# A change to a kernel

A Trainium2 kernel in Tile for eight cores. Each change is traced through the code before it is run; then its result is given, and at the end why.

## The inputs

From the reference program:

~~~python
D_MODEL = 1024
BATCH = 1
SEQ = 512
DEPTH = 2
N_A = DEPTH // 2
N_B = DEPTH - N_A
N_HEADS = 16
HEAD_DIM = D_MODEL // N_HEADS
D_FF = 2816
CONV_WIDTH = 31
Q_BLOCK = 128
RMS_EPS = 1e-6
LN_EPS = 1e-5
HALF_STEP = 0.5
kernel_name = "conformer_conv_stickbreaking_yoco"
_drawn_inputs = setup_float32
def setup_float32(seed: int = 0) -> dict:
    key = jax.random.key(0)
    ks = jax.random.split(key, 32)
    f32 = jnp.float32
    def w(k, shape, fan_in):
        return jax.random.normal(k, shape, f32) * (fan_in ** -0.5)
    def gain(k, shape):
        return 1.0 + 0.02 * jax.random.normal(k, shape, f32)
    def bias(k, shape):
        return 0.01 * jax.random.normal(k, shape, f32)
    D, F = D_MODEL, D_FF
    return {
        "x": jax.random.normal(ks[0], (BATCH, SEQ, D), f32),
        "ffn1_norm": gain(ks[1], (DEPTH, D)),
        "ffn1_w_gate": w(ks[2], (DEPTH, D, F), D),
        "ffn1_w_up": w(ks[3], (DEPTH, D, F), D),
        "ffn1_w_down": w(ks[4], (DEPTH, F, D), F),
        "mix_norm": gain(ks[5], (DEPTH, D)),
        "ffn2_norm": gain(ks[6], (DEPTH, D)),
        "ffn2_w_gate": w(ks[7], (DEPTH, D, F), D),
        "ffn2_w_up": w(ks[8], (DEPTH, D, F), D),
        "ffn2_w_down": w(ks[9], (DEPTH, F, D), F),
        "conv_w_pw1": w(ks[10], (N_A, D, 2 * D), D),
        "conv_b_pw1": bias(ks[11], (N_A, 2 * D)),
        "conv_w_dw": w(ks[12], (N_A, CONV_WIDTH, D), CONV_WIDTH),
        "conv_b_dw": bias(ks[13], (N_A, D)),
        "conv_ln_g": gain(ks[14], (N_A, D)),
        "conv_ln_b": bias(ks[15], (N_A, D)),
        "conv_w_pw2": w(ks[16], (N_A, D, D), D),
        "conv_b_pw2": bias(ks[17], (N_A, D)),
        "kv_norm": gain(ks[18], (D,)),
        "w_kv": w(ks[19], (D, 2 * D), D),
        "attn_w_q": w(ks[20], (N_B, D, D), D),
        "attn_w_o": w(ks[21], (N_B, D, D), D),
        "final_norm": gain(ks[22], (D,)),
    }
def setup_float32(seed=0):
    import zlib
    import numpy as np
    out = dict(_drawn_inputs(seed))
    spreads = {}
    factors = {'ffn1_norm': 4.834,
     'mix_norm': 4.086,
     'ffn2_norm': 5.833,
     'conv_b_pw1': 23.042,
     'conv_b_dw': 17.168,
     'conv_ln_g': 15.023,
     'conv_ln_b': 28.951,
     'conv_b_pw2': 20.68,
     'kv_norm': 17.689,
     'final_norm': 7.973}
    for name, (base, spread) in spreads.items():
        noise = np.random.default_rng([zlib.crc32(name.encode()), seed]).standard_normal(out[name].shape)
        drawn = base * np.exp(spread * noise) if base else spread * noise
        out[name] = __import__('jax').numpy.asarray(drawn.astype(out[name].dtype))
    for name, factor in factors.items():
        out[name] = (out[name] * factor).astype(out[name].dtype)
    return out
def setup_inputs():
    return {k: jnp.asarray(v).astype(jnp.bfloat16) for k, v in setup_float32(0).items()}
~~~

## The kernel

This version passes the check below.

~~~python
from concourse import mybir
import concourse.bass as bass
from concourse.masks import make_identity
W8 = ("core_a", "core_b", "hbm")
D = 1024
F = 352
HS = 1.0 / 16
G8 = [list(range(8))]
MT = [(0, 128), (128, 128), (256, 96)]
NP = 4
T = 512 // NP
STEP = 5.0
OT = T // 8
RMAGIC = 0x5F300000
RC2, RC1, RC0 = 0.4464016710382207, 3.111162578418036, 4.351400408252145
def input_shard_spec():
    s = {}
    for n in ("ffn1", "ffn2"):
        s[n + "_w_gate"] = (None, None, W8)
        s[n + "_w_up"] = (None, None, W8)
        s[n + "_w_down"] = (None, W8, None)
    s["conv_w_dw"] = (None, None, W8)
    s["conv_b_dw"] = (None, W8)
    s["conv_w_pw2"] = (None, None, W8)
    s["conv_b_pw2"] = (None, W8)
    s["attn_w_q"] = (None, None, W8)
    s["attn_w_o"] = (None, None, W8)
    return s
class Op:
    __slots__ = ("eng", "cost", "deps", "fn", "pool", "rel", "lat", "rank", "succ", "start", "end", "idx", "left", "bias", "off")
class Plan:
    def __init__(self, limits):
        self.ops, self.limits, self.off = [], limits, 0.0
    def add(self, eng, cost, deps, fn, pool=None, rel=(), lat=0.13, bias=0.0):
        o = Op()
        o.eng, o.cost, o.fn, o.lat, o.bias = eng, cost, fn, lat, bias
        o.rel = [r if isinstance(r, tuple) else (r, r.pool[0]) for r in rel]
        o.pool = pool.split() if pool else []
        o.deps = [d for d in deps if d is not None]
        o.succ, o.idx, o.off = [], len(self.ops), self.off
        self.ops.append(o)
        return o
    def order(self):
        for o in self.ops:
            for d in o.deps:
                d.succ.append(o)
        for o in reversed(self.ops):
            o.rank = o.bias + o.cost + max([o.lat + s.rank for s in o.succ], default=0.0)
            o.left = len(o.deps)
        free = {}
        alloc = {p: [] for p in self.limits}
        held = {}
        cand = [o for o in self.ops if o.left == 0]
        ready = {o.idx: 0.0 for o in cand}
        done = []
        while cand:
            best, bt = None, None
            ests = []
            for o in cand:
                e = max(ready[o.idx], free.get(o.eng, 0.0))
                for p in o.pool:
                    a = alloc[p]
                    k = len(a) - self.limits[p]
                    if k >= 0:
                        e = 1e9 if a[k] is None else max(e, a[k] + 0.13)
                if e >= 1e8:
                    continue
                ests.append((e, o))
            t0 = min(e for e, _ in ests)
            best = max((x for x in ests if x[0] <= t0 + 0.12), key=lambda x: (x[1].rank + x[1].off, -x[1].idx))
            e, o = best
            o.start, o.end = e, e + o.cost
            free[o.eng] = o.end
            for p in o.pool:
                held[o.idx, p] = len(alloc[p])
                alloc[p].append(None)
            for r, p in o.rel:
                alloc[p][held[r.idx, p]] = o.end
            cand.remove(o)
            done.append(o)
            for s in o.succ:
                s.left -= 1
                if s.left == 0:
                    ready[s.idx] = max(d.end + d.lat for d in s.deps)
                    cand.append(s)
        assert len(done) == len(self.ops)
        return sorted(done, key=lambda o: o.start)
def kernel(tc, ins, outs):
    nc = tc.nc
    bf = mybir.dt.bfloat16
    f32 = mybir.dt.float32
    fp = mybir.dt.float16
    i32 = mybir.dt.int32
    A = mybir.AluOpType
    AF = mybir.ActivationFunctionType
    SYNC = mybir.DependencyInfo(mybir.DependencyClass.Sync, mybir.DependencyReason.DATA)
    dve, act, pe, pool, sp = nc.vector, nc.scalar, nc.tensor, nc.gpsimd, nc.sync
    P = Plan({"mm": 4, "st": 2, "po": 2, "att": 3})
    R = range(NP)
    with (
        tc.sbuf_pool(name="w", bufs=1) as wp,
        tc.sbuf_pool(name="sb", bufs=1) as sb,
        tc.sbuf_pool(name="at", bufs=3) as ap_,
        tc.psum_pool(name="mm", bufs=4) as pmm,
        tc.psum_pool(name="st", bufs=2) as pst,
        tc.psum_pool(name="po", bufs=2) as ppo,
        tc.manual_schedule(),
    ):
        pid = sp.partition_id()
        last_pe = [None]
        def PE(cost, deps, fn, **kw):
            def go():
                last_pe[0] = fn()
            return P.add("PE", cost, deps, go, **kw)
        def DVE(cost, deps, fn, **kw):
            return P.add("DVE", cost, deps, fn, **kw)
        def ACT(cost, deps, fn, **kw):
            return P.add("ACT", cost, deps, fn, **kw)
        def POOL(cost, deps, fn, **kw):
            return P.add("POOL", cost, deps, fn, **kw)
        def pec(n, k):
            return k * max(n * 0.000513, 0.027)
        def ac(n):
            return 0.05 + n * 0.00084
        def dc(n):
            return 0.067 + n * 0.00104
        xt = wp.tile([NP * OT, D], bf, name="xt")
        vec0 = wp.tile([16, 128], bf, name="vec0")
        vec1 = wp.tile([106, 128], bf, name="vec1")
        vT0 = wp.tile([128, 16], f32, name="vT0")
        vT1 = wp.tile([128, 106], f32, name="vT1")
        ident = wp.tile([128, 128], bf, name="ident")
        ident16 = wp.tile([128, 128], fp, name="ident16")
        ones = wp.tile([128, 128], bf, name="ones")
        epsl = wp.tile([1, 128], f32, name="epsl")
        epsr = {e: wp.tile([1, OT], f32, name=f"epsr{i}") for i, e in enumerate((1e-6, 1e-5))}
        mneg = wp.tile([128, 128], bf, name="mneg")
        hbg = wp.tile([128, 1], f32, name="hbg")
        junk = wp.tile([128, 1], f32, name="junk")
        diag = wp.tile([128, 31, 128], bf, name="diag")
        xo = [wp.tile([128, 8, OT], f32, name=f"xo{q}") for q in R]
        hc = wp.tile([128, 30 + 512], fp, name="hc")
        kT = wp.tile([128, 512], fp, name="kT")
        vv = wp.tile([128, NP, 128], fp, name="vv")
        wpa = wp.tile([128, 8, 128], bf, name="wpa")
        wpg = wp.tile([128, 8, 128], bf, name="wpg")
        wp2 = wp.tile([128, 8, 128], bf, name="wp2")
        wk = wp.tile([128, 8, 128], bf, name="wk")
        wv = wp.tile([128, 8, 128], bf, name="wv")
        wq = wp.tile([128, 8, 128], bf, name="wq")
        wo = wp.tile([128, 8, 128], bf, name="wo")
        ags = [[wp.tile([128, 8, T * 8 // 8], fp, name=f"ag{q}_{i}") for i in range(3)] for q in R]
        rss = [[wp.tile([128, 8, T], fp, name=f"rs{q}_{i}") for i in range(2)] for q in R]
        a2s = [[wp.tile([128, 8, OT], fp, name=f"a2{q}_{i}") for i in range(3)] for q in R]
        fin = [wp.tile([128, 8, T], bf, name=f"fin{q}") for q in R]
        def consts():
            dve.memset(ones[:], 1.0)
            dve.memset(epsl[:], 1.0)
            for e in epsr:
                dve.memset(epsr[e][:], D * e)
            dve.memset(vec1[:], 0.0)
            dve.memset(hc[:, 0:30], 0.0)
            dve.memset(mneg[:], 0.0)
        o_c = DVE(0.5, [], consts)
        def load(cost, dst, src, eng=None, paced=True, lat=1.7, deps=()):
            def go():
                dma = (eng or sp).dma_start(out=dst, in_=src)
                if paced and last_pe[0] is not None:
                    tc.add_manual_dep(dma.ins, last_pe[0].ins.name, SYNC, reason="pace weight loads")
            return P.add("DMA", cost, deps, go, lat=lat)
        FW, FL = {}, {}
        for key, n, l in (("a0", "ffn1", 0), ("b0", "ffn2", 0), ("a1", "ffn1", 1), ("b1", "ffn2", 1)):
            FW[key] = (
                wp.tile([128, 8, F], bf, name=f"wg{key}"),
                wp.tile([128, 8, F], bf, name=f"wu{key}"),
                wp.tile([128, 3, D], bf, name=f"wd{key}"),
            )
        def ffn_loads(key, n, l):
            wg, wu, wd = FW[key]
            g = ins[n + "_w_gate"][l].rearrange("(c p) f -> p c f", p=128)
            u = ins[n + "_w_up"][l].rearrange("(c p) f -> p c f", p=128)
            d = ins[n + "_w_down"][l]
            og = [load(1.07, wg[:, c : c + 4, :], g[:, c : c + 4, :]) for c in (0, 4)]
            ou = [load(1.07, wu[:, c : c + 4, :], u[:, c : c + 4, :]) for c in (0, 4)]
            od = [load(0.78, wd[0:m, k, :], d[o : o + m, :]) for k, (o, m) in enumerate(MT)]
            FL[key] = (og, ou, od)
        l_x = []
        for q in R:
            l_x.append(
                load(0.1, xt[OT * q : OT * q + OT, :], ins["x"][0, bass.ds(pid * OT + T * q, OT), :], paced=False, lat=3.0)
            )
        l_v0 = load(0.03, vec0[:], ins["ffn1_norm"].rearrange("l (c f) -> (l c) f", f=128), eng=act, paced=False)
        ffn_loads("a0", "ffn1", 0)
        VC = {("ffn1_norm", 0): (vT0, 0), ("ffn1_norm", 1): (vT0, 8)}
        l_v1 = []
        row = 0
        def vload(rows, src, dst=None):
            nonlocal row
            dst = vec1[row : row + rows, :] if dst is None else dst
            l_v1.append(load(0.05, dst, src, paced=False, deps=[o_c]))
            row += rows
            return row - rows
        for n in ("mix_norm", "ffn2_norm"):
            r = vload(16, ins[n].rearrange("l (c f) -> (l c) f", f=128))
            VC[n, 0], VC[n, 1] = (vT1, r), (vT1, r + 8)
        for n in ("kv_norm", "final_norm"):
            VC[n] = (vT1, vload(8, ins[n].rearrange("(c f) -> c f", f=128)))
        for n in ("conv_ln_g", "conv_ln_b"):
            VC[n] = (vT1, vload(8, ins[n][0].rearrange("(c f) -> c f", f=128)))
        c_pw1 = vload(
            2,
            ins["conv_b_pw1"][0].rearrange("(w r f) -> w r f", w=2, r=8)[:, bass.ds(pid, 1), :],
            dst=vec1[row : row + 2, :].unsqueeze(1),
        )
        c_bdw = vload(1, ins["conv_b_dw"][:, :])
        c_bp2 = vload(1, ins["conv_b_pw2"][:, :])
        c_dw = vload(31, ins["conv_w_dw"][0])
        assert row <= 106
        w_pw1 = ins["conv_w_pw1"][0].rearrange("(c p) f -> p c f", p=128)
        l_pa = load(1.46, wpa[:], w_pw1[:, :, bass.ds(pid * 128, 128)])
        l_pg = load(1.46, wpg[:], w_pw1[:, :, bass.ds(pid * 128 + 1024, 128)])
        l_p2 = load(1.46, wp2[:], ins["conv_w_pw2"][0].rearrange("(c p) f -> p c f", p=128))
        ffn_loads("b0", "ffn2", 0)
        w_kv = ins["w_kv"].rearrange("(c p) f -> p c f", p=128)
        l_k = load(1.46, wk[:], w_kv[:, :, bass.ds(pid * 128, 128)])
        l_vw = load(1.46, wv[:], w_kv[:, :, bass.ds(pid * 128 + 1024, 128)])
        ffn_loads("a1", "ffn1", 1)
        l_q = load(1.46, wq[:], ins["attn_w_q"][0].rearrange("(c p) f -> p c f", p=128))
        l_o = load(1.46, wo[:], ins["attn_w_o"][0].rearrange("(c p) f -> p c f", p=128))
        ffn_loads("b1", "ffn2", 1)
        o_id = POOL(0.7, [], lambda: make_identity(nc, ident[:]))
        o_i16 = DVE(0.1, [o_id], lambda: dve.tensor_copy(ident16[:], ident[:]))
        o_tab = ACT(1.4, [o_c], lambda: act.activation(junk[:], ones[:, 0:1], AF.Silu), bias=100.0)
        o_neg = POOL(
            0.3,
            [o_c],
            lambda: pool.affine_select(
                out=mneg[:],
                in_=mneg[:],
                pattern=[[-1, 128]],
                compare_op=A.is_gt,
                fill=-1e30,
                base=0,
                channel_multiplier=1,
            ),
        )
        H = {}
        def tv(vec, vT, n, key):
            def go():
                H[key] = pst.tile([128, n], bf, name="st")
                return pe.transpose(H[key][:], vec[:], ident[0:n, 0:n])
            return go
        o_t0 = PE(0.1, [o_id, l_v0], tv(vec0, vT0, 16, "v0"), pool="st")
        o_v0 = DVE(0.1, [o_t0], lambda: dve.tensor_copy(vT0[:], H["v0"][:]), rel=[o_t0])
        o_t1 = PE(0.1, [o_id] + l_v1, tv(vec1, vT1, 106, "v1"), pool="st")
        o_v1 = DVE(0.2, [o_t1], lambda: dve.tensor_copy(vT1[:], H["v1"][:]), rel=[o_t1])
        o_hb = DVE(0.07, [o_v1], lambda: dve.tensor_scalar(hbg[:], vT1[:, c_pw1 + 1 : c_pw1 + 2], 0.5, None, A.mult))
        o_dg = []
        for k in range(31):
            def go(k=k):
                eng.tensor_scalar(diag[:, k, :], ident[:], vT1[:, c_dw + k : c_dw + k + 1], None, A.mult)
            eng = dve
            o_dg.append(DVE(0.16, [o_v1, o_id], go))
        def go():
            ps = H["x"] = pst.tile([128, 8, NP * OT], bf, name="st")
            for c in range(8):
                i = pe.transpose(ps[:, c, :], xt[:, c * 128 : c * 128 + 128], ident[0 : NP * OT, 0 : NP * OT])
            return i
        o_xt = PE(0.8, [o_id] + l_x, go, pool="st")
        o_x = []
        for q in R:
            def go(q=q):
                dve.tensor_copy(xo[q][:], H["x"][:, :, OT * q : OT * q + OT])
            o_x.append(DVE(0.2, [o_xt], go, rel=[o_xt] if q == NP - 1 else ()))
        NS = 72
        with tc.collective(
            replica_groups=G8,
            shared_outs=[t[:] for q in R for t in ags[q] + rss[q] + a2s[q] + [fin[q]]],
            sems=NS,
        ) as cc:
            sems = list(cc.sems)
            agn, rsn, a2n = [0] * NP, [0] * NP, [0] * NP
            def exchange(dst, srcf, wire, deps, **kw):
                def go():
                    s = sems.pop(0)
                    inc = cc.remote_dma_broadcast_einops(dst, srcf(), remote_sem=s, **kw)
                    cc.wait_inc(s, inc, acquire=[dst])
                o = POOL(0.06, deps, go, lat=0.35)
                return P.add("DMA", wire, [o], lambda: None, lat=0.25)
            def ring(bufs, cnt, q):
                b = bufs[q][cnt[q] % len(bufs[q])]
                cnt[q] += 1
                return b
            def allgather(q, srcf, deps):
                dst = ring(ags, agn, q)
                return dst, exchange(dst[:], srcf, 0.73, deps, repeat="R p f -> S p R f")
            def alltoall(q, srcf, deps):
                dst = ring(a2s, a2n, q)
                return dst, exchange(dst[:], srcf, 0.1, deps, rearrange="R p S f -> S p R f")
            def bc_t(ap):
                return ap.unsqueeze(1).to_broadcast([128, 8, OT])
            def gain(col):
                t, c = col
                return t[:, c : c + 8].unsqueeze(2).to_broadcast([128, 8, OT])
            def gdep(col):
                return o_v0 if col[0] is vT0 else o_v1
            def colsum(srcf, deps, key, eps=None):
                def go():
                    ps = H[key] = pst.tile([128, OT], f32, name="st")
                    src = srcf()
                    for c in range(8):
                        i = pe.matmul(
                            ps[:], lhsT=ones[:], rhs=src[:, c, :], start=(c == 0), stop=(c == 7 and eps is None)
                        )
                    if eps is not None:
                        i = pe.matmul(ps[:], lhsT=epsl[:], rhs=epsr[eps][:], start=False, stop=True)
                    return i
                return PE(0.3, deps + [o_c], go, pool="st")
            def rsqrt(key, o, q):
                def a():
                    H["y0", q] = sb.tile([128, OT], f32, name=f"y0{q}")
                    dve.tensor_scalar(
                        H["y0", q][:].bitcast(i32), H[key][:].bitcast(i32), -0.5, float(RMAGIC), A.mult, A.add
                    )
                def b():
                    H["yt", q] = sb.tile([128, OT], f32, name=f"yt{q}")
                    dve.tensor_tensor(H["yt", q][:], H["y0", q][:], H["y0", q][:], A.mult)
                def c():
                    dve.tensor_tensor(H["yt", q][:], H["yt", q][:], H[key][:], A.mult)
                def d():
                    H["yb", q] = sb.tile([128, OT], f32, name=f"yb{q}")
                    dve.scalar_tensor_tensor(H["yb", q][:], H["yt", q][:], RC1, H["yt", q][:], A.subtract, A.mult)
                def e():
                    t = H[key + "y"] = sb.tile([128, OT], f32, name=f"yy{q}")
                    dve.scalar_tensor_tensor(t[:], H["yb", q][:], RC0, H["y0", q][:], A.add, A.mult)
                p = o
                for i, f in enumerate((a, b, c, d, e)):
                    p = DVE(0.1, [p], f, rel=[o] if i == 2 else ())
                return p
            RK = RC2 * 32.0
            def rstd(q, o_xo, tag):
                def go():
                    H["sq", q] = sb.tile([128, 8, OT], bf, name=f"sq{q}")
                    act.activation(H["sq", q][:], xo[q][:], AF.Square)
                o = ACT(ac(T), [o_xo], go)
                o = colsum(lambda: H["sq", q], [o], tag, 1e-6)
                return rsqrt(tag, o, q)
            def scaled(q, tag, col, o_xo, o_y, dt=fp, nm="u"):
                def g():
                    H["xg", nm, q] = sb.tile([128, 8, OT], f32, name=f"xg{nm}{q}")
                    pool.tensor_tensor(H["xg", nm, q][:], xo[q][:], gain(col), A.mult)
                og = POOL(0.3, [o_xo, gdep(col)], g)
                def go():
                    H[nm, q] = sb.tile([128, 8, OT], dt, name=f"{nm}{q}")
                    dve.scalar_tensor_tensor(
                        H[nm, q][:], H["xg", nm, q][:], RK, bc_t(H[tag + "y"][:]), A.mult, A.mult
                    )
                return DVE(dc(T), [og, o_y], go)
            def flat(t):
                return t[:].rearrange("p c t -> p (c t)")
            def norm_gather(q, col, o_xo, tag):
                oy = rstd(q, o_xo, tag)
                ou = scaled(q, tag, col, o_xo, oy)
                dst, o = allgather(q, lambda: flat(H["u", q]), [ou])
                return dst[:].rearrange("p r (c t) -> p r c t", c=8), o
            def ffn(q, key, u, o_u):
                wg, wu, wd = FW[key]
                og, ou, od = FL[key]
                o_h = []
                for k, (o, m) in enumerate(MT):
                    def mm(half, w, k=k, o=o, m=m):
                        def go():
                            if half == 0:
                                H["gu", q, k] = pmm.tile([128, 2, T], f32, name="mm")
                            ps = H["gu", q, k]
                            for c in range(8):
                                i = pe.matmul(
                                    ps[0:m, half, :],
                                    lhsT=w[:, c, o : o + m],
                                    rhs=u[:, :, c, :],
                                    start=(c == 0),
                                    stop=(c == 7),
                                )
                            return i
                        return go
                    o_g = PE(pec(T, 8), [o_u] + og, mm(0, wg), pool="mm", lat=0.1)
                    o_p = PE(pec(T, 8), [o_u, o_g] + ou, mm(1, wu), lat=0.1)
                    def silu(k=k, m=m):
                        H["sg", q, k] = sb.tile([128, T], f32, name=f"sg{q}{k % 2}")
                        act.activation(H["sg", q, k][0:m, :], H["gu", q, k][0:m, 0, :], AF.Silu)
                    def mul(k=k, m=m):
                        if k == 0:
                            H["hT", q] = sb.tile([128, 3, T], fp, name=f"hT{q}")
                        dve.scalar_tensor_tensor(
                            H["hT", q][0:m, k, :],
                            H["sg", q, k][0:m, :],
                            HS,
                            H["gu", q, k][0:m, 1, :],
                            A.mult,
                            A.mult,
                        )
                    o_s = ACT(ac(T), [o_g], silu)
                    o_h.append(DVE(dc(T), [o_s, o_p] + o_h[-1:], mul, rel=[o_g]))
                ev = []
                for jp in range(2):
                    def down(jp=jp):
                        ps = H["dn", q, jp] = pmm.tile([128, 4, T], f32, name="mm")
                        for j4 in range(4):
                            j = 4 * jp + j4
                            for k, (o, m) in enumerate(MT):
                                i = pe.matmul(
                                    ps[:, j4, :],
                                    lhsT=wd[0:m, k, j * 128 : j * 128 + 128],
                                    rhs=H["hT", q][0:m, k, :],
                                    start=(k == 0),
                                    stop=(k == 2),
                                )
                        return i
                    o_d = PE(pec(T, 12), o_h + od, down, pool="mm", lat=0.1)
                    def evac(eng, lo, hi, jp=jp):
                        def go():
                            if ("snd", q, key) not in H:
                                H["snd", q, key] = sb.tile([128, 8, 8, OT], fp, name=f"send{q}")
                            dst = H["snd", q, key][:, :, 4 * jp + lo : 4 * jp + hi, :].rearrange("p s j t -> p j s t")
                            src = H["dn", q, jp][:, lo:hi, :].rearrange("p j (s t) -> p j s t", s=8)
                            if eng is act:
                                act.activation(dst, src, AF.Copy)
                            else:
                                dve.tensor_copy(dst, src)
                        return go
                    if jp == 0:
                        ev.append(ACT(ac(4 * T), [o_d], evac(act, 0, 4), rel=[o_d]))
                    else:
                        e0 = ACT(ac(2 * T), [o_d], evac(act, 0, 2))
                        ev += [e0, DVE(dc(2 * T), [o_d, e0], evac(dve, 2, 4), rel=[o_d])]
                        e0 = ev[-1]
                        e0.deps.remove(ev[-2])
                rb = ring(rss, rsn, q)
                o_rs = exchange(
                    rb[:],
                    lambda: H["snd", q, key][:].rearrange("p s j t -> p s (j t)"),
                    0.73,
                    ev,
                    rearrange="R p S f -> S p R f",
                )
                def f1():
                    H["l1", q] = sb.tile([128, 4, T], fp, name=f"l1{q}")
                    dve.tensor_tensor(H["l1", q][:], rb[:, 0:4, :], rb[:, 4:8, :], A.add)
                def f2():
                    H["l2", q] = sb.tile([128, 2, T], fp, name=f"l2{q}")
                    dve.tensor_tensor(H["l2", q][:], H["l1", q][:, 0:2, :], H["l1", q][:, 2:4, :], A.add)
                def f3(i):
                    def go():
                        xf = flat(xo[q])
                        dve.scalar_tensor_tensor(xf, H["l2", q][:, i, :], 0.5 / HS, xf, A.mult, A.add)
                    return go
                o = DVE(0.33, [o_rs], f1)
                o = DVE(0.2, [o], f2)
                o = DVE(dc(T), [o], f3(0))
                return DVE(dc(T), [o], f3(1))
            def proj(ps, w, u):
                for c in range(8):
                    i = pe.matmul(ps, lhsT=w[:, c, :], rhs=u(c), start=(c == 0), stop=(c == 7))
                return i
            o_hc = []
            def conv(q, o_xo):
                u, o_u = norm_gather(q, VC["mix_norm", 0], o_xo, f"m{q}")
                def pa():
                    H["cv", q] = pmm.tile([128, 2, T], f32, name="mm")
                    return proj(H["cv", q][:, 1, :], wpg, lambda c: u[:, :, c, :])
                def pb():
                    return proj(H["cv", q][:, 0, :], wpa, lambda c: u[:, :, c, :])
                o_g = PE(pec(T, 8), [o_u, l_pg], pa, pool="mm", lat=0.1)
                o_a = PE(pec(T, 8), [o_g, l_pa], pb, lat=0.1)
                def g1():
                    H["cg", q] = sb.tile([128, T], f32, name=f"sg{q}0")
                    act.activation(H["cg", q][:], H["cv", q][:, 1, :], AF.Tanh, bias=hbg[:], scale=0.5)
                def g2():
                    dve.tensor_scalar(H["cg", q][:], H["cg", q][:], 0.5, 0.5, A.mult, A.add)
                def g3():
                    dve.scalar_tensor_tensor(
                        hc[:, 30 + T * q : 30 + T * q + T],
                        H["cv", q][:, 0, :],
                        vT1[:, c_pw1 : c_pw1 + 1],
                        H["cg", q][:],
                        A.add,
                        A.mult,
                    )
                o = ACT(ac(T), [o_g, o_hb], g1)
                o = DVE(0.15, [o], g2)
                o = DVE(dc(T), [o, o_a, o_v1], g3, rel=[o_g])
                o_hc.append(o)
                def dw():
                    ps = H["dw", q] = pmm.tile([128, T], f32, name="mm")
                    for k in range(31):
                        i = pe.matmul(
                            ps[:],
                            lhsT=diag[:, k, :],
                            rhs=hc[:, T * q + k : T * q + k + T],
                            start=(k == 0),
                            stop=(k == 30),
                        )
                    return i
                o_d = PE(pec(T, 31), o_hc[-2:] + o_dg, dw, pool="mm", lat=0.1)
                def ev():
                    H["cs", q] = sb.tile([128, T], fp, name=f"cs{q}")
                    act.activation(H["cs", q][:], H["dw", q][:], AF.Identity, bias=vT1[:, c_bdw : c_bdw + 1])
                o = ACT(ac(T), [o_d], ev, rel=[o_d])
                cr, o_cr = alltoall(q, lambda: H["cs", q][:].rearrange("p (s t) -> p s t", s=8), [o])
                o_mu = colsum(lambda: cr, [o_cr], f"mu{q}")
                def l1():
                    H["nmu", q] = sb.tile([128, OT], f32, name=f"nmu{q}")
                    dve.tensor_scalar(H["nmu", q][:], H[f"mu{q}"][:], -1.0 / D, None, A.mult)
                def l2():
                    H["xc", q] = sb.tile([128, 8, OT], f32, name=f"xc{q}")
                    dve.tensor_tensor(H["xc", q][:], cr[:], bc_t(H["nmu", q][:]), A.add)
                def l3():
                    H["sq", q] = sb.tile([128, 8, OT], bf, name=f"sq{q}")
                    act.activation(H["sq", q][:], H["xc", q][:], AF.Square)
                def l4():
                    H["xl", q] = sb.tile([128, 8, OT], f32, name=f"xl{q}")
                    pool.tensor_tensor(H["xl", q][:], H["xc", q][:], gain(VC["conv_ln_g"]), A.mult)
                o = DVE(0.1, [o_mu], l1, rel=[o_mu])
                o_xc = DVE(dc(T), [o, o_cr], l2)
                o_sq = ACT(ac(T), [o_xc], l3)
                o_xl = POOL(0.3, [o_xc, o_v1], l4)
                o_s = colsum(lambda: H["sq", q], [o_sq], f"ls{q}", 1e-5)
                o_y = rsqrt(f"ls{q}", o_s, q)
                def l5():
                    dve.scalar_tensor_tensor(
                        H["xl", q][:], H["xl", q][:], RK, bc_t(H[f"ls{q}y"][:]), A.mult, A.mult
                    )
                def l6():
                    dve.tensor_tensor(H["xl", q][:], H["xl", q][:], gain(VC["conv_ln_b"]), A.add)
                def l7():
                    H["ca", q] = sb.tile([128, 8, OT], fp, name=f"ca{q}")
                    act.activation(H["ca", q][:], H["xl", q][:], AF.Silu)
                o = DVE(dc(T), [o_y, o_xl], l5)
                o = DVE(dc(T), [o], l6)
                o = ACT(ac(T), [o], l7)
                ca, o_ca = allgather(q, lambda: flat(H["ca", q]), [o])
                cav = ca[:].rearrange("p r (c t) -> p r c t", c=8)
                return out_proj(q, wp2, lambda c: cav[:, :, c, :], [o_ca, l_p2], o_xo, vT1[:, c_bp2 : c_bp2 + 1])
            def out_proj(q, w, rhs, deps, o_xo, bias):
                def mm():
                    H["op", q] = pmm.tile([128, T], f32, name="mm")
                    return proj(H["op", q][:], w, rhs)
                o_m = PE(pec(T, 8), deps, mm, pool="mm", lat=0.1)
                def ev():
                    t = H["oe", q] = sb.tile([128, T], fp, name=f"cs{q}")
                    if bias is None:
                        act.activation(t[:], H["op", q][:], AF.Copy)
                    else:
                        act.activation(t[:], H["op", q][:], AF.Identity, bias=bias)
                o = ACT(ac(T), [o_m], ev, rel=[o_m])
                d, o = alltoall(q, lambda: H["oe", q][:].rearrange("p (s t) -> p s t", s=8), [o])
                def add():
                    dve.tensor_tensor(xo[q][:], xo[q][:], d[:], A.add)
                return DVE(dc(T), [o, o_xo], add)
            o_kt, o_vv = [], []
            def kv(q, u, o_u):
                def mk():
                    H["kv", q] = pmm.tile([128, 2, T], f32, name="mm")
                    return proj(H["kv", q][:, 0, :], wk, lambda c: u[:, :, c, :])
                def mv():
                    return proj(H["kv", q][:, 1, :], wv, lambda c: u[:, :, c, :])
                o_k = PE(pec(T, 8), [o_u, l_k], mk, pool="mm", lat=0.1)
                o_v = PE(pec(T, 8), [o_k, l_vw], mv, lat=0.1)
                o1 = ACT(ac(T), [o_k], lambda: act.activation(kT[:, T * q : T * q + T], H["kv", q][:, 0, :], AF.Copy))
                o_kt.append(o1)
                def ev():
                    H["vt", q] = sb.tile([128, T], fp, name=f"vt{q}")
                    dve.tensor_copy(H["vt", q][:], H["kv", q][:, 1, :])
                o2 = DVE(dc(T), [o_v, o1], ev, rel=[o_k])
                def tr():
                    H["pv", q] = pst.tile([128, T], fp, name="st")
                    return pe.transpose(H["pv", q][:], H["vt", q][:], ident16[:])
                o3 = PE(0.07, [o2, o_i16], tr, pool="st", lat=0.1)
                o_vv.append(DVE(dc(T), [o3], lambda: dve.tensor_copy(vv[:, q, :], H["pv", q][:]), rel=[o3]))
            def attention(q, o_xo):
                u, o_u = norm_gather(q, VC["mix_norm", 1], o_xo, f"n{q}")
                n = (q + 1) * T
                nb = q + 1
                def mq():
                    H["qp", q] = pmm.tile([128, T], f32, name="mm")
                    return proj(H["qp", q][:], wq, lambda c: u[:, :, c, :])
                o_q = PE(pec(T, 8), [o_u, l_q], mq, pool="mm", lat=0.1)
                def eq():
                    H["qT", q] = sb.tile([128, T], fp, name=f"qT{q}")
                    act.activation(H["qT", q][:], H["qp", q][:], AF.Copy)
                o_q = ACT(ac(T), [o_q], eq, rel=[o_q])
                o_po = []
                for e in range(2):
                    pr = slice(64 * e, 64 * e + 64)
                    def mz(e=e, pr=pr):
                        pz = H["pz", q, e] = pmm.tile([128, 512], f32, name="mm")
                        if q:
                            pe.matmul(pz[:, 0 : n - T], lhsT=H["qT", q][pr, :], rhs=kT[pr, 0 : n - T], start=True, stop=True)
                        pe.matmul(pz[:, n - T : n], lhsT=H["qT", q][pr, :], rhs=kT[pr, n - T : n], start=True, stop=False)
                        return pe.matmul(pz[:, n - T : n], lhsT=ident[:], rhs=mneg[:], start=False, stop=True)
                    o_z = PE(pec(n, 1) + 0.07, [o_q, o_neg] + o_kt[: q + 1], mz, pool="mm att", lat=0.1)
                    def th(e=e):
                        H["th", q, e] = ap_.tile([128, 512], f32, name="th")
                        act.activation(H["th", q, e][:, 0:n], H["pz", q, e][:, 0:n], AF.Tanh, scale=0.0625)
                    def omb(e=e):
                        t = H["th", q, e]
                        dve.tensor_scalar(t[:, 0:n], t[:, 0:n], -0.5, 0.5, A.mult, A.add)
                    def scan(e=e):
                        c = H["P", q, e] = ap_.tile([128, 513], f32, name="P")
                        dve.memset(c[:, n : n + 1], 1.0)
                        rv = H["th", q, e][:, 0:n][:, ::-1]
                        dve.tensor_tensor_scan(c[:, 0:n][:, ::-1], rv, rv, 1.0, A.mult, A.bypass)
                    def sub(e=e):
                        c = H["P", q, e]
                        t = H["wt", q, e] = ap_.tile([128, 512], fp, name="wt")
                        dve.tensor_tensor(t[:, 0:n], c[:, 1 : n + 1], c[:, 0:n], A.subtract)
                    o = ACT(ac(n), [o_z], th, rel=[o_z])
                    o = DVE(0.067 + n * 0.0006, [o], omb)
                    o = DVE(0.1 + dc(n), [o], scan)
                    o = DVE(dc(n), [o], sub)
                    def tr(e=e):
                        pt = H["pt", q, e] = pmm.tile([128, 512], fp, name="mm")
                        for m in range(nb):
                            i = pe.transpose(
                                pt[:, T * m : T * m + T], H["wt", q, e][:, T * m : T * m + T], ident16[:]
                            )
                        return i
                    o_r = PE(pec(T, nb), [o], tr, pool="mm", lat=0.1)
                    def cp(e=e):
                        t = H["wT", q, e] = ap_.tile([128, 512], fp, name="wT")
                        act.activation(t[:, 0:n], H["pt", q, e][:, 0:n], AF.Copy)
                    o = ACT(ac(n), [o_r], cp, rel=[o_r])
                    def mo(e=e, pr=pr):
                        if e == 0:
                            H["po", q] = ppo.tile([128, T], f32, name="po")
                        for m in range(nb):
                            i = pe.matmul(
                                H["po", q][pr, :],
                                lhsT=vv[:, m, pr],
                                rhs=H["wT", q, e][:, T * m : T * m + T],
                                start=(m == 0),
                                stop=(m == nb - 1),
                            )
                        return i
                    o_po.append(
                        PE(pec(T, nb), [o] + o_vv[: q + 1] + o_po, mo, pool="po" if e == 0 else None, rel=[(o_z, "att")], lat=0.1)
                    )
                def ev():
                    H["os", q] = sb.tile([128, T], fp, name=f"os{q}")
                    act.activation(H["os", q][:], H["po", q][:], AF.Copy)
                o = ACT(ac(T), o_po, ev, rel=[o_po[0]])
                d, o = allgather(q, lambda: H["os", q][:], [o])
                return out_proj(q, wo, lambda c: d[:, c, :], [o, l_o], o_xo, None)
            def finish(q, o_xo):
                o_y = rstd(q, o_xo, f"f{q}")
                o_u = scaled(q, f"f{q}", VC["final_norm"], o_xo, o_y)
                def tr():
                    ps = H["ft", q] = pst.tile([128, 128], fp, name="st")
                    for g in range(4):
                        i = pe.transpose(
                            ps[32 * g : 32 * g + 32, :],
                            H["u", q][:, 2 * g : 2 * g + 2, :].rearrange("p c t -> p (c t)"),
                            ident16[:],
                        )
                    return i
                o_t = PE(0.3, [o_u, o_i16], tr, pool="st", lat=0.1)
                def cp():
                    H["fs", q] = sb.tile([128, 128], bf, name=f"fs{q}")
                    dve.tensor_copy(H["fs", q][:], H["ft", q][:])
                o = DVE(dc(T), [o_t], cp, rel=[o_t])
                o = exchange(fin[q][:], lambda: H["fs", q][:], 0.73, [o], repeat="R p f -> S p R f")
                def st():
                    dst = outs[0][0, T * q : T * q + T, :].rearrange("(r t) (c e) -> c t r e", r=8, c=8)
                    for c in range(8):
                        eng = sp if c % 2 == 0 else act
                        eng.dma_start(out=dst[c], in_=fin[q][OT * c : OT * c + OT, :, :])
                P.add("DMA", 1.5, [o], st, lat=2.0)
            st = list(o_x)
            for q in R:
                P.off = STEP * (NP - 1 - q)
                u, o_u = norm_gather(q, VC["ffn1_norm", 0], st[q], f"a{q}")
                st[q] = ffn(q, "a0", u, o_u)
            for q in R:
                P.off = STEP * (NP - 1 - q)
                st[q] = conv(q, st[q])
            for q in R:
                P.off = STEP * (NP - 1 - q)
                u, o_u = norm_gather(q, VC["ffn2_norm", 0], st[q], f"b{q}")
                st[q] = ffn(q, "b0", u, o_u)
            for q in R:
                P.off = STEP * (NP - 1 - q)
                oy = rstd(q, st[q], f"c{q}")
                ou = scaled(q, f"c{q}", VC["ffn1_norm", 1], st[q], oy)
                d1, o1 = allgather(q, lambda q=q: flat(H["u", q]), [ou])
                ou = scaled(q, f"c{q}", VC["kv_norm"], st[q], oy, nm="uk")
                d2, o2 = allgather(q, lambda q=q: flat(H["uk", q]), [ou])
                kv(q, d2[:].rearrange("p r (c t) -> p r c t", c=8), o2)
                st[q] = ffn(q, "a1", d1[:].rearrange("p r (c t) -> p r c t", c=8), o1)
            for q in R:
                P.off = STEP * (NP - 1 - q)
                st[q] = attention(q, st[q])
            for q in R:
                P.off = STEP * (NP - 1 - q)
                u, o_u = norm_gather(q, VC["ffn2_norm", 1], st[q], f"d{q}")
                st[q] = ffn(q, "b1", u, o_u)
            for q in R:
                P.off = STEP * (NP - 1 - q)
                finish(q, st[q])
            for o in P.order():
                o.fn()
            print('PLAN', max(o.end for o in P.ops))
~~~

## The check

Each version is built for the chip and then run in the instruction-level simulator with its race detector on. The run must end, and the outputs must be finite and agree with the reference within bounds. A version can fail by a data race, a semaphore race, a deadlock, NaN or inf, wrong values, a read of memory that it has not written, or a refusal by the build. The simulator fills memory that was never written with NaN and refuses most reads of bytes that still belong to an earlier tile. Tile gives a tile its slot at its first write; tiles of one tag take their slots in the order in which the code first writes them, while other ready work may be reordered; a deadlock over slots is found when the kernel is built.

## Change 1, to the kernel above

~~~diff
--- before.py
+++ after.py
@@ -44,7 +44,16 @@
         for o in self.ops:
             for d in o.deps:
                 d.succ.append(o)
-        for o in reversed(self.ops):
+        topo, left = [], {o.idx: len(o.deps) for o in self.ops}
+        todo = [o for o in self.ops if not o.deps]
+        while todo:
+            o = todo.pop()
+            topo.append(o)
+            for s in o.succ:
+                left[s.idx] -= 1
+                if left[s.idx] == 0:
+                    todo.append(s)
+        for o in reversed(topo):
             o.rank = o.bias + o.cost + max([o.lat + s.rank for s in o.succ], default=0.0)
             o.left = len(o.deps)
         free = {}
@@ -124,7 +133,7 @@
             return 0.05 + n * 0.00084
         def dc(n):
             return 0.067 + n * 0.00104
-        xt = wp.tile([NP * OT, D], bf, name="xt")
+        xt = wp.tile([OT, NP, D], bf, name="xt")
         vec0 = wp.tile([16, 128], bf, name="vec0")
         vec1 = wp.tile([106, 128], bf, name="vec1")
         vT0 = wp.tile([128, 16], f32, name="vT0")
@@ -150,7 +159,7 @@
         wq = wp.tile([128, 8, 128], bf, name="wq")
         wo = wp.tile([128, 8, 128], bf, name="wo")
         ags = [[wp.tile([128, 8, T * 8 // 8], fp, name=f"ag{q}_{i}") for i in range(3)] for q in R]
-        rss = [[wp.tile([128, 8, T], fp, name=f"rs{q}_{i}") for i in range(2)] for q in R]
+        rss = [[wp.tile([128, 8, T], fp, name=f"rs{q}_{i}") for i in range(1)] for q in R]
         a2s = [[wp.tile([128, 8, OT], fp, name=f"a2{q}_{i}") for i in range(3)] for q in R]
         fin = [wp.tile([128, 8, T], bf, name=f"fin{q}") for q in R]
         def consts():
@@ -162,12 +171,16 @@
             dve.memset(hc[:, 0:30], 0.0)
             dve.memset(mneg[:], 0.0)
         o_c = DVE(0.5, [], consts)
-        def load(cost, dst, src, eng=None, paced=True, lat=1.7, deps=()):
+        def load(cost, dst, src, eng=None, paced=True, lat=1.7, deps=(), after=None):
             def go():
                 dma = (eng or sp).dma_start(out=dst, in_=src)
                 if paced and last_pe[0] is not None:
                     tc.add_manual_dep(dma.ins, last_pe[0].ins.name, SYNC, reason="pace weight loads")
-            return P.add("DMA", cost, deps, go, lat=lat)
+            o = P.add("DMA", cost, deps, go, lat=lat)
+            if after:
+                AFTER.setdefault(after, []).append(o)
+            return o
+        AFTER = {}
         FW, FL = {}, {}
         for key, n, l in (("a0", "ffn1", 0), ("b0", "ffn2", 0), ("a1", "ffn1", 1), ("b1", "ffn2", 1)):
             FW[key] = (
@@ -175,20 +188,25 @@
                 wp.tile([128, 8, F], bf, name=f"wu{key}"),
                 wp.tile([128, 3, D], bf, name=f"wd{key}"),
             )
-        def ffn_loads(key, n, l):
+        def ffn_loads(key, n, l, after=None):
             wg, wu, wd = FW[key]
             g = ins[n + "_w_gate"][l].rearrange("(c p) f -> p c f", p=128)
             u = ins[n + "_w_up"][l].rearrange("(c p) f -> p c f", p=128)
             d = ins[n + "_w_down"][l]
-            og = [load(1.07, wg[:, c : c + 4, :], g[:, c : c + 4, :]) for c in (0, 4)]
-            ou = [load(1.07, wu[:, c : c + 4, :], u[:, c : c + 4, :]) for c in (0, 4)]
-            od = [load(0.78, wd[0:m, k, :], d[o : o + m, :]) for k, (o, m) in enumerate(MT)]
+            og = [load(1.07, wg[:, c : c + 4, :], g[:, c : c + 4, :], after=after) for c in (0, 4)]
+            ou = [load(1.07, wu[:, c : c + 4, :], u[:, c : c + 4, :], after=after) for c in (0, 4)]
+            od = [load(0.78, wd[0:m, k, :], d[o : o + m, :], after=after) for k, (o, m) in enumerate(MT)]
             FL[key] = (og, ou, od)
         l_x = []
-        for q in R:
-            l_x.append(
-                load(0.1, xt[OT * q : OT * q + OT, :], ins["x"][0, bass.ds(pid * OT + T * q, OT), :], paced=False, lat=3.0)
+        l_x.append(
+            load(
+                0.9,
+                xt[:].unsqueeze(2),
+                ins["x"][0].rearrange("(q r t) e -> t q r e", q=NP, r=8)[:, :, bass.ds(pid, 1), :],
+                paced=False,
+                lat=2.6,
             )
+        )
         l_v0 = load(0.03, vec0[:], ins["ffn1_norm"].rearrange("l (c f) -> (l c) f", f=128), eng=act, paced=False)
         ffn_loads("a0", "ffn1", 0)
         VC = {("ffn1_norm", 0): (vT0, 0), ("ffn1_norm", 1): (vT0, 8)}
@@ -197,7 +215,7 @@
         def vload(rows, src, dst=None):
             nonlocal row
             dst = vec1[row : row + rows, :] if dst is None else dst
-            l_v1.append(load(0.05, dst, src, paced=False, deps=[o_c]))
+            l_v1.append(load(0.45, dst, src, paced=False, deps=[o_c]))
             row += rows
             return row - rows
         for n in ("mix_norm", "ffn2_norm"):
@@ -217,17 +235,17 @@
         c_dw = vload(31, ins["conv_w_dw"][0])
         assert row <= 106
         w_pw1 = ins["conv_w_pw1"][0].rearrange("(c p) f -> p c f", p=128)
-        l_pa = load(1.46, wpa[:], w_pw1[:, :, bass.ds(pid * 128, 128)])
-        l_pg = load(1.46, wpg[:], w_pw1[:, :, bass.ds(pid * 128 + 1024, 128)])
-        l_p2 = load(1.46, wp2[:], ins["conv_w_pw2"][0].rearrange("(c p) f -> p c f", p=128))
-        ffn_loads("b0", "ffn2", 0)
+        l_pa = load(1.46, wpa[:], w_pw1[:, :, bass.ds(pid * 128, 128)], after="a0")
+        l_pg = load(1.46, wpg[:], w_pw1[:, :, bass.ds(pid * 128 + 1024, 128)], after="a0")
+        l_p2 = load(1.46, wp2[:], ins["conv_w_pw2"][0].rearrange("(c p) f -> p c f", p=128), after="a0")
+        ffn_loads("b0", "ffn2", 0, "a0")
         w_kv = ins["w_kv"].rearrange("(c p) f -> p c f", p=128)
-        l_k = load(1.46, wk[:], w_kv[:, :, bass.ds(pid * 128, 128)])
-        l_vw = load(1.46, wv[:], w_kv[:, :, bass.ds(pid * 128 + 1024, 128)])
-        ffn_loads("a1", "ffn1", 1)
-        l_q = load(1.46, wq[:], ins["attn_w_q"][0].rearrange("(c p) f -> p c f", p=128))
-        l_o = load(1.46, wo[:], ins["attn_w_o"][0].rearrange("(c p) f -> p c f", p=128))
-        ffn_loads("b1", "ffn2", 1)
+        l_k = load(1.46, wk[:], w_kv[:, :, bass.ds(pid * 128, 128)], after="b0")
+        l_vw = load(1.46, wv[:], w_kv[:, :, bass.ds(pid * 128 + 1024, 128)], after="b0")
+        ffn_loads("a1", "ffn1", 1, "b0")
+        l_q = load(1.46, wq[:], ins["attn_w_q"][0].rearrange("(c p) f -> p c f", p=128), after="a1")
+        l_o = load(1.46, wo[:], ins["attn_w_o"][0].rearrange("(c p) f -> p c f", p=128), after="a1")
+        ffn_loads("b1", "ffn2", 1, "a1")
         o_id = POOL(0.7, [], lambda: make_identity(nc, ident[:]))
         o_i16 = DVE(0.1, [o_id], lambda: dve.tensor_copy(ident16[:], ident[:]))
         o_tab = ACT(1.4, [o_c], lambda: act.activation(junk[:], ones[:, 0:1], AF.Silu), bias=100.0)
@@ -252,7 +270,7 @@
             return go
         o_t0 = PE(0.1, [o_id, l_v0], tv(vec0, vT0, 16, "v0"), pool="st")
         o_v0 = DVE(0.1, [o_t0], lambda: dve.tensor_copy(vT0[:], H["v0"][:]), rel=[o_t0])
-        o_t1 = PE(0.1, [o_id] + l_v1, tv(vec1, vT1, 106, "v1"), pool="st")
+        o_t1 = PE(0.1, [o_id] + l_v1, tv(vec1, vT1, 106, "v1"), pool="st", bias=-1000.0)
         o_v1 = DVE(0.2, [o_t1], lambda: dve.tensor_copy(vT1[:], H["v1"][:]), rel=[o_t1])
         o_hb = DVE(0.07, [o_v1], lambda: dve.tensor_scalar(hbg[:], vT1[:, c_pw1 + 1 : c_pw1 + 2], 0.5, None, A.mult))
         o_dg = []
@@ -261,17 +279,17 @@
                 eng.tensor_scalar(diag[:, k, :], ident[:], vT1[:, c_dw + k : c_dw + k + 1], None, A.mult)
             eng = dve
             o_dg.append(DVE(0.16, [o_v1, o_id], go))
-        def go():
-            ps = H["x"] = pst.tile([128, 8, NP * OT], bf, name="st")
-            for c in range(8):
-                i = pe.transpose(ps[:, c, :], xt[:, c * 128 : c * 128 + 128], ident[0 : NP * OT, 0 : NP * OT])
-            return i
-        o_xt = PE(0.8, [o_id] + l_x, go, pool="st")
         o_x = []
         for q in R:
-            def go(q=q):
-                dve.tensor_copy(xo[q][:], H["x"][:, :, OT * q : OT * q + OT])
-            o_x.append(DVE(0.2, [o_xt], go, rel=[o_xt] if q == NP - 1 else ()))
+            def tr(q=q):
+                ps = H["x", q] = pst.tile([128, 8, OT], bf, name="st")
+                for c in range(8):
+                    i = pe.transpose(ps[:, c, :], xt[:, q, c * 128 : c * 128 + 128], ident[0:OT, 0:OT])
+                return i
+            P.off = STEP * (NP - 1 - q)
+            o = PE(0.4, [o_id] + l_x, tr, pool="st")
+            o_x.append(DVE(0.2, [o], lambda q=q: dve.tensor_copy(xo[q][:], H["x", q][:]), rel=[o]))
+        P.off = 0.0
         NS = 72
         with tc.collective(
             replica_groups=G8,
@@ -385,6 +403,8 @@
                         return go
                     o_g = PE(pec(T, 8), [o_u] + og, mm(0, wg), pool="mm", lat=0.1)
                     o_p = PE(pec(T, 8), [o_u, o_g] + ou, mm(1, wu), lat=0.1)
+                    for w in AFTER.pop(key, ()):
+                        w.deps.append(o_p)
                     def silu(k=k, m=m):
                         H["sg", q, k] = sb.tile([128, T], f32, name=f"sg{q}{k % 2}")
                         act.activation(H["sg", q, k][0:m, :], H["gu", q, k][0:m, 0, :], AF.Silu)
~~~

### Trace

**1. The hunks, in order.**
- `order()`: ranks are computed over a `topo` list instead of `self.ops`.
- `xt`: `[64, D]` becomes `[16, 4, D]`.
- `rss`: one buffer per q instead of two.
- `load`/`ffn_loads`: an `after` key collects loads in `AFTER`.
- x load: four DMAs become one.
- `vload` cost becomes 0.45.
- Later weight loads are gated with `after="a0"/"b0"/"a1"`.
- `o_t1`: `bias=-1000.0`.
- x transpose: one "st" tile becomes four, keyed `H["x", q]`.
- `ffn`: `AFTER.pop(key, ())` appends `o_p` to the gated loads' deps.

**2. Topological rank.** A gated load has a lower idx than the `o_p` it now depends on, so `reversed(self.ops)` would read `s.rank` before it was set. The new list pops ops whose count has reached 0. `succ` is filled just before, so it contains the appended deps. Duplicate deps count equally in `left` and `succ`. Every op enters `topo`, and gets `rank` and `left`, exactly if the graph has no cycle.

**3. Is there a cycle?** The first `ffn` with key "a0" is q=0, k=0. Its `o_p` needs `u`, `og` and `ou` of a0, which are ungated; `u` needs `o_v0`, not `o_v1`. The loads wpa, wpg, wp2 and b0 hang on it. `b0`'s first `o_p` needs conv(0) and the b0 weights, all gated by a0; wk, wv and a1 hang on it. `a1`'s first `o_p` gates wq, wo and b1. The chain a0, b0, a1 runs forward only. `AFTER = {}` is bound before any call with a key, `load` returns the op, and `o.deps` is a list, so `append` works. Every reader of a gated weight names its load: `l_pg`, `l_pa`, `l_p2`, `l_k`, `l_vw`, `l_q`, `l_o`, `og`, `ou`, `od`.

**4. Pacing.** At emission a load waits on `last_pe[0]`, a PE instruction already emitted. The pacing waits point backwards in one emitted order, and that order is the same on all cores, so by themselves they close no cycle on the SP queue.

**5. x load.** The source `"(q r t) e -> t q r e"` with q=4, r=8 gives t=16: `[16, 4, 8, 1024]`, cut to `[16, 4, 1, 1024]`. The token is 128q + 16·pid + t, equal to the old `pid * OT + T * q + t`. The destination `xt[:].unsqueeze(2)` is `[16, 4, 1, 1024]`. Its dim 0 is the partition and the later steps stay inside an 8192-byte row, as the Trainium skill's DMA page requires for SBUF. The last dim is contiguous. The `bass.ds(pid, 1)` on an inner dim with a matching unit dim has the form of the `conv_b_pw1` load.

**6. Transposes.** For q=0, c=0 the input is `xt[:, 0, 0:128]`, 16 partitions by 128; the identity is 16x16; the output `ps[:, 0, :]` is 128 by 16 bf16. Column c starts at byte 32c and has 16 elements, so each run is even and 4-byte aligned, and the 2-byte pair writes of the PSUM page land in place. Last trip c=7 ends at byte 256, within one bank. `dve.tensor_copy(xo[q][:], H["x", q][:])` reads `[128, 8, 16]` into the same shape. Lambda and `tr` bind q by default argument. `o_xt` and `H["x"]` have no remaining reader.

**7. "st" slots.** Limit 2, all allocated by PE ops, so plan order and emitted order agree. Each new op carries `pool="st"` and its copy carries `rel=[o]`. The four tiles and the two `v0`/`v1` tiles therefore rotate through released slots.

**8. Space.** `xt` grows from 2 KiB to 8 KiB per partition. `rss` loses four tiles of 8·128·2 = 2 KiB. The net is 2 KiB less.

**9. Can a remote write overwrite `rb` before it is read?** This is the sharpest place: `b[cnt % 1]` is the same buffer for a0, b0, a1 and b1. Take cores X and Y, q=0. Y's a0 read is `f1`, `rb[:, 0:4, :]` and `rb[:, 4:8, :]`. It feeds `l1`, then `f2`, `f3`, `xo`, and Y's next gather. X's b0 send takes `H["snd", q, key]`, made by matmuls over `u[:, :, c, :]`, which reads all eight sources, after `wait_inc(s, inc, acquire=[dst])`. So X's b0 write follows Y's b0 gather, which follows Y's conv and Y's `f1`. For a1 the link is the c gather `d1`; for b1 it is attention's exchanges and the d gather. Each path is a chain of data dependencies through semaphores, on every schedule. One buffer is enough.

**10. Semaphores.** Per q: 2+4+2+3+3+2+1 = 17 exchanges, 68 in all, under `NS = 72`, each popping a new one.

**11. `ags` rings under the new timing.** The ninth gather (d, slot 2) overwrites the uk buffer. X sends d only after Y's out_proj data, and Y's attention needs `o_kt[: q + 1]` and `o_vv[: q + 1]`, so Y's `kv` has read uk. No timing enters.

**12. Does the new plan order break a tag without a dep?** `sg{q}{k % 2}`: `silu` of k=2 takes the slot of k=0, and nothing in the plan orders it after `mul` of k=0. If three `o_g` ran before `ou` arrived, the emitted order could wait on itself, where something that `mul` of k=0 needs is emitted behind `silu` of k=2 on ACT. For a0: x occupies DMA to about 0.9, og to 3.1, ou to 5.2, ready near 6.9. `u` needs x at 3.5, transpose, square, sum, five rsqrt steps, scaling and the wire: about 8. So `o_p` is ready when `o_g` is. For b0: loads start near 8.5, and conv must first wait for `o_v1`, whose loads rank lowest, so b0's weights come first. For a1: about 12 from the gate to `u`, while og and ou take 4.3 plus 1.7. b1 has all of attention. These are estimates of the plan, but the margins exceed one microsecond.

**13. `bias=-1000.0`.** It lowers `o_t1` and the ten `vload`s only as a choice among ready ops; the gated work ahead of them is finite. `gdep` and `o_dg` still wait for `o_v1`, so vT1 is not read early. `o_c` keeps its other successors' rank, and the vec1 memset still precedes the loads through `deps=[o_c]`.

**14. uk against `xo`.** `xg` for uk reads `xo[q]` on Pool with no plan edge before a1's `f3`. It is ready with `xo`, and `f3` comes a full FFN and an exchange later, so it is emitted first.

**15. Forecast.** No fault follows from the printed lines. The riskiest new access is the reused single `rss` buffer, closed by the chain from `f1` through the next gather's `acquire=[dst]` to the next send. A smaller risk remains in the plan-order estimates of step 12. A pass is expected.

Verdict before the run: it passes the check (chance of passing: 83 in 100).

### Result

The version passed the check.

## Why change 1 passed

A near version read memory that it had not written, or went out of bounds:

~~~text
concourse.bass_interp.WorkerFailure: Worker process crashed during simulation: 2 (exit code 1), 3 (exit code 1), 4 (exit code 1), 5 (exit code 1), 6 (exit code 1), 7 (exit code 1), 8 (exit code 1)
Worker 2 raised ValueError: xt_116: access pattern [[16384, 4], [1, 16384]] at element offset 0, with 2-byte elements, spans bytes [0, 32768) of each partition, counted from the tensor's first byte there, but the tensor's bytes there are [0, 2048). On trn2 a run past the end does not wrap into the next partition: it lands on whatever is allocated after the tensor in the same one. Keep the access inside the tensor, or allocate one tensor that covers the whole range
[cut]
~~~

From that version to this one (the hunks that bear on the fault; 8 others are left out):

~~~diff
--- before.py
+++ after.py
@@ -125,5 +134,5 @@
         def dc(n):
             return 0.067 + n * 0.00104
-        xt = wp.tile([NP * OT, D], bf, name="xt")
+        xt = wp.tile([OT, NP, D], bf, name="xt")
         vec0 = wp.tile([16, 128], bf, name="vec0")
         vec1 = wp.tile([106, 128], bf, name="vec1")
@@ -189,6 +202,6 @@
             load(
                 0.9,
-                xt[:].rearrange("(q o t) e -> q o t e", q=NP, o=1),
-                ins["x"][0].rearrange("(q r t) e -> q r t e", q=NP, r=8)[:, bass.ds(pid, 1), :, :],
+                xt[:].unsqueeze(2),
+                ins["x"][0].rearrange("(q r t) e -> t q r e", q=NP, r=8)[:, :, bass.ds(pid, 1), :],
                 paced=False,
                 lat=2.6,
@@ -267,15 +280,15 @@
             eng = dve
             o_dg.append(DVE(0.16, [o_v1, o_id], go))
-        def go():
-            ps = H["x"] = pst.tile([128, 8, NP * OT], bf, name="st")
-            for c in range(8):
-                i = pe.transpose(ps[:, c, :], xt[:, c * 128 : c * 128 + 128], ident[0 : NP * OT, 0 : NP * OT])
-            return i
-        o_xt = PE(0.8, [o_id] + l_x, go, pool="st")
         o_x = []
         for q in R:
-            def go(q=q):
-                dve.tensor_copy(xo[q][:], H["x"][:, :, OT * q : OT * q + OT])
-            o_x.append(DVE(0.2, [o_xt], go, rel=[o_xt] if q == NP - 1 else ()))
+            def tr(q=q):
+                ps = H["x", q] = pst.tile([128, 8, OT], bf, name="st")
+                for c in range(8):
+                    i = pe.transpose(ps[:, c, :], xt[:, q, c * 128 : c * 128 + 128], ident[0:OT, 0:OT])
+                return i
+            P.off = STEP * (NP - 1 - q)
+            o = PE(0.4, [o_id] + l_x, tr, pool="st")
+            o_x.append(DVE(0.2, [o], lambda q=q: dve.tensor_copy(xo[q][:], H["x", q][:]), rel=[o]))
+        P.off = 0.0
         NS = 72
         with tc.collective(
~~~

The place most likely to break is the merged x load. The near version kept `xt` as `[NP * OT, D]` and wrote through `xt[:].rearrange("(q o t) e -> q o t e", q=NP, o=1)`. There dim 0 is q, stepping 16 rows (16·1024 = 16384 elements, count 4), and t and e merge into a run of 16384. The message prints exactly `[[16384, 4], [1, 16384]]`. A DMA takes its partitions from dim 0 alone, so each run covers 32768 bytes of one partition, while `xt` owns 2048 there. The rule stands both in the message and in the Trainium skill's DMA page, and they agree.

This version makes t the partition: `xt = wp.tile([OT, NP, D], bf, name="xt")` with `xt[:].unsqueeze(2)` has dim 0 of 16 partitions, one row each. q steps 1024 elements inside a row of 4·1024·2 = 8192 bytes, so nothing leaves the row. The source, reordered to `"(q r t) e -> t q r e"`, keeps token 128q + 16·pid + t. The reader changes with it: `xt[:, q, c * 128 : c * 128 + 128]` with `ident[0:OT, 0:OT]`.

In the passing kernel above, four separate loads into `xt[OT * q : OT * q + OT, :]` protected this place.

On a chip. No chip run of this version is shown, and a pass in the simulator leaves that open.

The trace in hindsight. Step 5 decided it: it names dim 0 as the partition and bounds the later steps by the 8192-byte row. Step 9 correctly closes the single `rss` buffer: each next write into it follows, through a gather from all eight cores, the `f1` that read it.
One number in step 12 is low: "loads start near 8.5". With `u` near 8, two `pec(T, 8)` of 0.525 and two latencies of 0.1 put the gated loads near 9.2 at the earliest; the conclusion stands.
Recounted as right: 68 exchanges, the ninth gather in slot 2, ten vector loads, 2 KiB less space.
Steps 12 and 14 rest on estimated plan times, not on an edge. The pass settles both doubts for this schedule only.

To carry over. When several row loads are merged into one DMA into SBUF, check that only dim 0 of the destination steps partitions and that all later dims fit in the bytes the tile owns per partition; if not, keep the loads separate, as in the passing kernel above, or change the access pattern, or the tile's layout together with its readers.
